# A change to a kernel

A Trainium2 kernel in Tile for eight cores. Each change is traced through the code before it is run; then its result is given, and at the end why.

## The inputs

From the reference program:

~~~python
D_MODEL = 1024
BATCH = 1
SEQ = 256
DEPTH = 1
DN_HEADS = 8
DN_HEAD_DIM = 128
DN_WIDTH = DN_HEADS * DN_HEAD_DIM
DN_CONV = 4
DN_CHUNK = 64
MOBA_HEADS = 8
MOBA_HEAD_DIM = 128
MOBA_WIDTH = MOBA_HEADS * MOBA_HEAD_DIM
MOBA_BLOCK = 256
MOBA_TOPK = 3
MOBA_QCHUNK = 16
REL_BUCKETS = 32
REL_MAX_DIST = 2048
N_BRANCH = 2
SPLITS = (3 * DN_WIDTH, DN_WIDTH, DN_HEADS, DN_HEADS, 3 * MOBA_WIDTH, MOBA_WIDTH, N_BRANCH * D_MODEL)
D_IN_PROJ = sum(SPLITS)
NORM_EPS = 1e-6
NEG_INF = -1e30
kernel_name = 'hybrid_deltanet_moba_block'
_drawn_inputs = setup_float32
def setup_float32(seed: int = 0) -> dict:
    key = jax.random.key(0)
    ks = jax.random.split(key, 12)
    f32 = jnp.float32
    x = jax.random.normal(ks[0], (BATCH, SEQ, D_MODEL), f32)
    norm_pre_w = 1.0 + 0.1 * jax.random.normal(ks[1], (D_MODEL,), f32)
    w_in = jax.random.normal(ks[2], (D_MODEL, D_IN_PROJ), f32) * D_MODEL ** -0.5
    b_gate = 0.1 * jax.random.normal(ks[3], (N_BRANCH * D_MODEL,), f32)
    conv_w = jax.random.normal(ks[4], (DN_CONV, 3 * DN_WIDTH), f32) * DN_CONV ** -0.5
    dn_a_log = jnp.log(jax.random.uniform(ks[5], (DN_HEADS,), f32, minval=1.0, maxval=16.0))
    dt = jnp.exp(jax.random.uniform(ks[6], (DN_HEADS,), f32, minval=math.log(1e-3), maxval=math.log(1e-1)))
    dn_dt_bias = dt + jnp.log(-jnp.expm1(-dt))
    dn_onorm_w = 1.0 + 0.1 * jax.random.normal(ks[7], (DN_HEAD_DIM,), f32)
    rel_bias = 0.5 * jax.random.normal(ks[8], (REL_BUCKETS, MOBA_HEADS), f32)
    w_branch = jax.random.normal(ks[9], (N_BRANCH, DN_WIDTH, D_MODEL), f32) * DN_WIDTH ** -0.5
    w_out = jax.random.normal(ks[10], (D_MODEL, D_MODEL), f32) * D_MODEL ** -0.5
    norm_post_w = 1.0 + 0.1 * jax.random.normal(ks[11], (D_MODEL,), f32)
    return {'x': x, 'norm_pre_w': norm_pre_w, 'w_in': w_in, 'b_gate': b_gate, 'conv_w': conv_w,
            'dn_a_log': dn_a_log, 'dn_dt_bias': dn_dt_bias, 'dn_onorm_w': dn_onorm_w,
            'rel_bias': rel_bias, 'w_branch': w_branch, 'w_out': w_out, 'norm_post_w': norm_post_w}
def setup_float32(seed=0):
    import zlib
    import numpy as np
    out = dict(_drawn_inputs(seed))
    spreads = {}
    factors = {}
    for name, (base, spread) in spreads.items():
        noise = np.random.default_rng([zlib.crc32(name.encode()), seed]).standard_normal(out[name].shape)
        drawn = base * np.exp(spread * noise) if base else spread * noise
        out[name] = __import__('jax').numpy.asarray(drawn.astype(out[name].dtype))
    for name, factor in factors.items():
        out[name] = (out[name] * factor).astype(out[name].dtype)
    return out
def setup_inputs():
    return {k: jnp.asarray(v).astype(jnp.bfloat16) for k, v in setup_float32(0).items()}
~~~

## The kernel

This version passes the check below.

~~~python
import math
import numpy as np
import ml_dtypes
from concourse import mybir, bass
from concourse.masks import make_identity
F32 = mybir.dt.float32
BF = mybir.dt.bfloat16
ALU = mybir.AluOpType
ACT = mybir.ActivationFunctionType
AX = mybir.AxisListType
SCALE = 128.0 ** -0.5
NEG = -1e30
def input_shard_spec():
    all8 = ("core_a", "core_b", "hbm")
    return {
        "rel_bias": (None, all8),
        "dn_a_log": (all8,),
        "dn_dt_bias": (all8,),
        "w_branch": (None, None, all8),
        "w_out": (None, all8),
        "norm_post_w": (all8,),
    }
def _consts():
    p = np.arange(128)[:, None]
    f = np.arange(128)[None, :]
    J = (p + f == 127).astype(np.float32)
    up = f > p
    m8 = up & (p // 8 == f // 8)
    m32 = up & (p // 32 == f // 32) & ~m8
    m128 = up & (p // 32 != f // 32)
    blocks = [("m8", -1.0 * m8), ("m32", -1.0 * m32), ("m128", -1.0 * m128), ("J", J)]
    off = {}
    o = 0
    for nme, b in blocks:
        off[nme] = o
        o += b.shape[1]
    main = np.concatenate([np.asarray(b, np.float32) for _, b in blocks], 1).astype(ml_dtypes.bfloat16)
    n = np.arange(384)
    dist = 255 - n
    d = np.maximum(dist, 1).astype(np.float32)
    large = 16 + (np.log(d / np.float32(16)) / np.float32(math.log(128.0)) * np.float32(16)).astype(np.int32)
    bkt = np.where(np.maximum(dist, 0) < 16, np.maximum(dist, 0), np.minimum(large, 31))
    E = np.zeros((33, 384), np.float32)
    for b in range(32):
        E[b] = ((bkt == b) & (dist >= 0))
    E[32] = np.where(dist < 0, NEG, 0.0)
    return main, off, E.astype(ml_dtypes.bfloat16)
def kernel(tc, ins, outs):
    nc = tc.nc
    x, w = ins["x"], ins["w_in"]
    cnp, off, enp = _consts()
    cd = nc.inline_tensor(cnp, name="cblk")
    cd = cd.ap() if hasattr(cd, "ap") else cd
    ed = nc.inline_tensor(enp, name="eblk")
    ed = ed.ap() if hasattr(ed, "ap") else ed
    EN = mybir.EngineType
    with tc.sbuf_pool(name="sb", bufs=1) as pool, tc.psum_pool(name="ps", bufs=1) as pp, \
            tc.manual_schedule(engines={EN.PE, EN.Activation, EN.DVE, EN.SP, EN.Pool}):
        cnt = [0]
        def sb(shape, dt=BF, name=None):
            cnt[0] += 1
            return pool.tile(shape, dt, name=name or f"t{cnt[0]}")
        def ps(tag, shape=(128, 512), dt=F32, bufs=None):
            cnt[0] += 1
            kw = {} if bufs is None else {"bufs": bufs}
            return pp.tile(list(shape), dt, name=f"p{cnt[0]}", tag=tag, **kw)
        def pj():
            return ps("pj", bufs=2)
        def ms_():
            return ps("m", bufs=2)
        V, A, P, T, S = nc.vector, nc.scalar, nc.gpsimd, nc.tensor, nc.sync
        def mm(out, lhsT, rhs, start=True, stop=True):
            T.matmul(out, lhsT=lhsT, rhs=rhs, start=start, stop=stop, skip_group_check=True)
        def f2(t_):
            return t_[:].rearrange("p a b -> p (a b)")
        xt = sb([128, 2, 1024])
        prm = sb([12, 128])
        prm2 = sb([3, 128])
        prn = sb([9, 128])
        wbd = sb([128, 8, 16])
        scb = sb([128, 2])
        rel = sb([33, 1])
        Ec = sb([33, 384])
        C = sb([128, cnp.shape[1]], BF, "C")
        for t in range(2):
            A.dma_start(out=xt[:, t, :], in_=x[0, 128 * t:128 * t + 128, :])
        A.dma_start(out=prn[0:8, :], in_=ins["norm_pre_w"].rearrange("(k p) -> k p", p=128))
        A.preload_act_table_set("natural_log_exp_and_others")
        pid = S.partition_id()
        def wslice(base):
            t_ = sb([128, 8, 128])
            S.dma_start(out=t_[:], in_=w[:, bass.ds(pid * 128 + base, 128)].rearrange("(k p) c -> p k c", p=128))
            return t_
        wk = wslice(1024)
        S.dma_start(out=wbd[:], in_=w[:, 4096:4112].rearrange("(k p) c -> p k c", p=128))
        S.dma_start(out=prm[0:12, :], in_=ins["conv_w"].rearrange("t (i c) -> (t i) c", i=3)[:, bass.ds(pid * 128, 128)])
        S.dma_start(out=scb[:, 1:2], in_=ins["dn_dt_bias"].rearrange("(o e) -> o e", o=1).broadcast_to([128, 1]))
        S.dma_start(out=scb[:, 0:1], in_=ins["dn_a_log"].rearrange("(o e) -> o e", o=1).broadcast_to([128, 1]))
        wq = wslice(0)
        S.dma_start(out=C[:], in_=cd[:, :])
        wv = wslice(2048)
        S.dma_start(out=rel[0:32, :], in_=ins["rel_bias"][:, :])
        S.dma_start(out=Ec[:], in_=ed[:, :])
        wqb = wslice(4112)
        wkb = wslice(5136)
        wvb = wslice(6160)
        row = sb([1, 384])
        hk = sb([128, 256])
        ra = row[:]
        def c(nme):
            return C[:, off[nme]:off[nme] + 128]
        wrm = sb([128, 256])
        V.memset(wrm[:], 0.0)
        idb_ = sb([128, 128])
        idb = idb_[:]
        V.memset(idb, 0.0)
        ones = sb([128, 128])
        V.memset(ones[:], 1.0)
        V.memset(rel[32:33, :], 1.0)
        epsc = sb([128, 1], F32)
        V.memset(epsc[:], 1e-6)
        NG = sb([128, 256])
        V.memset(NG[:], 0.0)
        vpid = V.partition_id()
        make_identity(nc, idb, nomemset=True)
        UU = sb([128, 3, 128])
        P.memset(f2(UU), 1.0)
        for i in (0, 2):
            P.affine_select(out=UU[:, i, :], in_=UU[:, i, :], compare_op=ALU.is_ge, fill=0.0, base=0, pattern=[[1, 128]], channel_multiplier=-1)
        P.affine_select(out=NG[:, 128:256], in_=NG[:, 128:256], compare_op=ALU.is_ge, fill=NEG, base=0, pattern=[[1, 128]], channel_multiplier=-1)
        phalf = sb([128, 2, 2], F32)
        P.memset(phalf[:, 0, :], 0.5)
        P.memset(phalf[:, 1, :], -0.5)
        eh = float(np.float32(ml_dtypes.bfloat16(1e-6)))
        epk = sb([128, 1])
        P.memset(epk[:], 0.0)
        P.memset(epk[0:2, :], 1e-6 - eh)
        P.memset(epk[0:1, :], eh)
        pads = []
        for i in range(3):
            pad = sb([128, 259])
            P.memset(pad[:, 0:3], 0.0)
            pads.append(pad)
        qpad, kpad, vpad = pads
        pw = ms_()
        def warm(n, cols=256):
            for i in range(n):
                mm(pw[:, 0:cols], wrm[:, 0:128], wrm[:, 0:cols])
        warm(11)
        ssq = sb([128, 2], F32)
        junk = sb([128, 1024])
        junk2 = sb([128, 1024])
        V.scalar_tensor_tensor(junk2[:], xt[:, 0, :], 1.0, xt[:, 0, :], op0=ALU.mult, op1=ALU.mult, accum_out=ssq[:, 0:1])
        A.activation(junk[:], xt[:, 1, :], ACT.Square, accum_out=ssq[:, 1:2])
        px = [ps("I%d" % h, (128, 2, 512), BF) for h in range(4)]
        def xtr(t):
            for k in range(8):
                T.transpose(px[k // 2][:, k % 2, 128 * t:128 * t + 128], xt[:, t, 128 * k:128 * k + 128], idb)
        pT = pj()
        pTb = pT[:].bitcast(BF)
        xtr(0)
        T.transpose(pTb[:, 0:8], prn[0:8, :], idb_[0:8, 0:8])
        xtr(1)
        npc = sb([128, 8], F32)
        V.tensor_copy(npc[:], pTb[:, 0:8])
        hT = sb([128, 8, 256])
        def hev(k, eng):
            if eng == "A":
                A.activation(hT[:, k, :], px[k // 2][:, k % 2, 0:256], ACT.Copy, scale=npc[:, k:k + 1])
            else:
                V.tensor_scalar(hT[:, k, :], px[k // 2][:, k % 2, 0:256], npc[:, k:k + 1], None, ALU.mult)
        lr = sb([128, 2], F32)
        r = sb([128, 2], F32)
        eac = sb([128, 2], F32)
        wsel = sb([128, 8, 2])
        dr = sb([128, 2, 128])
        wbv = wbd[:].rearrange("p k (w h) -> p k w h", w=2)
        A.activation(lr[:], ssq[:], ACT.Ln, scale=1.0 / 1024, bias=epsc[:])
        hev(4, "A")
        A.activation(r[:], lr[:], ACT.Exp, scale=-0.5)
        hev(6, "A")
        A.activation(dr[:, 1, :], idb, ACT.Copy, scale=r[:, 1:2])
        A.activation(eac[:], scb[:], ACT.Exp)
        for k in (0, 1, 2, 3, 5):
            hev(k, "V")
        V.tensor_scalar(wsel[:, :, 0:1], wbv[:, :, 0, bass.ds(vpid, 1)], -1.0, None, ALU.mult)
        V.tensor_copy(wsel[:, :, 1:2], wbv[:, :, 1, bass.ds(vpid, 1)])
        hev(7, "V")
        P.tensor_scalar(dr[:, 0, :], idb, r[:, 0:1], 1.0, ALU.mult, ALU.mult)
        pk = pj()
        pbd = ms_()
        prb = ps("I0")
        pTc = ps("I1", (128, 1024), BF)
        mm(pbd[:, 0:4], wrm[:, 0:128], wrm[:, 0:4], True, False)
        def bd(k, last=False):
            for t in range(2):
                mm(pbd[:, 2 * t:2 * t + 2], hT[:, k, 128 * t:128 * t + 128], wsel[:, k, :], False, last and t == 1)
        def pkm(k, first=False, last=False):
            mm(pk[:, 0:256], wk[:, k, :], hT[:, k, :], first, last)
        for k in (0, 1, 4, 2, 3):
            pkm(k, k == 0)
        T.transpose(pTc[:, 0:12], prm[0:12, :], idb_[0:12, 0:12])
        for k in (0, 1, 4, 2, 3, 5, 6, 7):
            bd(k, k == 7)
        for t in range(2):
            mm(prb[:, 128 * t:128 * t + 128], ones[:], dr[:, t, :])
        for k in (5, 6, 7):
            pkm(k, False, k == 7)
        GG0 = ps("I2")
        GG1 = ps("I3")
        mm(GG0[:, 0:128], idb, NG[:, 128:256], True, False)
        mm(GG1[:, 0:256], idb, NG[:, 0:256], True, False)
        pc = sb([128, 12], F32)
        V.tensor_scalar(pc[:], pTc[:, 0:12], 0.5, None, ALU.mult)
        dg = sb([128, 12, 128])
        def tap(i, j, eng):
            o_ = dg[:, 3 * j + i, :]
            s_ = pc[:, 3 * j + i:3 * j + i + 1]
            if eng is P:
                P.tensor_scalar(o_, idb, s_, 1.0, ALU.mult, ALU.mult)
            elif eng is V:
                V.tensor_scalar(o_, idb, s_, None, ALU.mult)
            else:
                A.activation(o_, idb, ACT.Copy, scale=s_)
        tap(1, 0, P)
        tap(1, 1, P)
        tap(1, 3, A)
        scf = sb([128, 1], F32)
        nea = sb([128, 1], F32)
        V.tensor_copy(scf[:], scb[:, 1:2])
        V.tensor_scalar(nea[:], eac[:, 0:1], -1.0, None, ALU.mult)
        zz = sb([128, 2, 2], F32)
        V.tensor_tensor(zz[:].rearrange("p w t -> p t w"), pbd[:, 0:4].rearrange("p (t w) -> p t w", t=2),
                        r[:].rearrange("p (t o) -> p t o", o=1).to_broadcast([128, 2, 2]), ALU.mult)
        ee = sb([128, 2, 2], F32)
        A.activation(f2(ee), f2(zz), ACT.Exp)
        rb = sb([128, 256], F32)
        A.copy(rb[:], prb[:, 0:256])
        rbb = sb([128, 256])
        el = sb([128, 2, 2], F32)
        nz = sb([128, 2], F32)
        V.tensor_scalar(el[:, 1, :], ee[:, 1, :], eac[:, 1:2], 1e18, ALU.mult, ALU.min)
        V.tensor_scalar(el[:, 0, :], ee[:, 0, :], 1e18, None, ALU.min)
        V.tensor_tensor(kpad[:, 3:259], pk[:, 0:256], rb[:], ALU.mult)
        V.tensor_scalar(nz[:], zz[:, 1, :], scf[:], nea[:], ALU.add, ALU.mult)
        tap(1, 2, V)
        lz = sb([128, 2, 2], F32)
        A.activation(f2(lz), f2(el), ACT.Ln, bias=1.0)
        A.preload_act_table_set("exp_and_others")
        hN = sb([128, 8, 256])
        for k in (7, 6, 5):
            P.tensor_tensor(hN[:, k, :], hT[:, k, :], rb[:], ALU.mult)
        def hn(k):
            V.tensor_tensor(hN[:, k, :], hT[:, k, :], rbb[:], ALU.mult)
        g = sb([128, 2], F32)
        ghl = sb([128, 2, 2])
        V.scalar_tensor_tensor(g[:], lz[:, 1, :], nea[:], nz[:], op0=ALU.mult, op1=ALU.min)
        V.scalar_tensor_tensor(ghl[:, 0, :], lz[:, 1, :], nea[:], nz[:], op0=ALU.mult, op1=ALU.min)
        lb = sb([128, 2], F32)
        V.tensor_tensor(lb[:], lz[:, 0, :], zz[:, 0, :], ALU.max)
        V.tensor_tensor(ghl[:, 1, :], g[:], ghl[:, 0, :], ALU.subtract)
        V.tensor_copy(rbb[:], rb[:])
        hn(0)
        def projmm(p_, wt, h_, ks=range(8), first=0, last=7):
            for k in ks:
                mm(p_[:, 0:256], wt[:, k, :], h_[:, k, :], k == first, k == last)
        def convmm(p_, pad, i):
            for tap_ in range(4):
                mm(p_[:, 256:512], dg[:, 3 * tap_ + i, :], pad[:, tap_:tap_ + 256], tap_ == 0, tap_ == 3)
        pq = pj()
        projmm(pq, wq, hT, range(0, 5))
        convmm(pk, kpad, 1)
        gb = lambda a, t: ghl[:, a, t:t + 1].to_broadcast([128, 128])
        pgc = ms_()
        projmm(pq, wq, hT, range(5, 6))
        for t in range(2):
            for a in range(2):
                mm(pgc[:, t:t + 1], UU[:, 0, :], ghl[:, a, t:t + 1], a == 0, a == 1)
        for a in range(2):
            mm(GG0[:, 0:128], gb(a, 0), UU[:, 0, :], False, a == 1)
        for a in range(2):
            mm(GG1[:, 128:256], gb(a, 1), UU[:, 2, :], False, False)
            mm(GG1[:, 0:128], gb(a, 0), ones[:], False, False)
            mm(GG1[:, 0:128], gb(a, 1), UU[:, 2, :], False, a == 1)
        projmm(pq, wq, hT, range(6, 8))
        ngc = sb([128, 2], F32)
        V.scalar_tensor_tensor(ngc[:], pgc[:, 0:2], -1.0, lb[:], op0=ALU.mult, op1=ALU.subtract)
        th = sb([128, 256], F32)
        A.activation(th[:], pk[:, 256:512], ACT.Tanh)
        D = sb([128, 384])
        A.activation(D[:, 0:128], GG0[:, 0:128], ACT.Exp, bias=ngc[:, 0:1])
        A.activation(D[:, 256:384], GG1[:, 128:256], ACT.Exp, bias=ngc[:, 1:2])
        A.activation(D[:, 128:256], GG1[:, 0:128], ACT.Exp, bias=ngc[:, 0:1])
        D8 = sb([128, 2, 128])
        P.tensor_tensor(D8[:, 0, :], D[:, 0:128], c("m8"), ALU.mult)
        P.tensor_tensor(D8[:, 1, :], D[:, 256:384], c("m8"), ALU.mult)
        P.tensor_tensor(hN[:, 4, :], hT[:, 4, :], rb[:], ALU.mult)
        kT = sb([128, 256])
        V.scalar_tensor_tensor(kT[:], th[:], 1.0, pk[:, 256:512], op0=ALU.add, op1=ALU.mult)
        hn(1)
        ksq = sb([128, 256])
        V.tensor_tensor(ksq[:], kT[:], kT[:], ALU.mult)
        hn(2)
        hn(3)
        pS = ps("I1")
        pv = ps("I0")
        po_ = (7, 0, 6, 1, 5, 2, 3, 4)
        mm(pS[:, 0:128], kT[:, 0:128], kT[:, 0:128])
        mm(pS[:, 256:384], kT[:, 128:256], kT[:, 128:256])
        mm(pS[:, 128:256], kT[:, 0:128], kT[:, 128:256])
        projmm(pv, wv, hN, po_[0:1], 7, 4)
        pss = ms_()
        for t in range(2):
            mm(pss[:, t:t + 1], ones[:], epk[:], True, False)
            mm(pss[:, t:t + 1], ksq[:, 128 * t:128 * t + 128], ones[:, 0:1], False, True)
        prow = ms_()
        mm(prow[0:1, 0:384], rel[:], Ec[:, 0:384])
        A.copy(row[:], prow[0:1, 0:384])
        projmm(pv, wv, hN, po_[1:8], 7, 4)
        wzb = wslice(7184)
        S.dma_start(out=hk[:], in_=bass.AP(tensor=ra.tensor, offset=ra.offset, ap=[[ra.ap[0][0], 1], [1, 128], [1, 256]]))
        S.dma_start(out=prm2[0:1, :], in_=ins["dn_onorm_w"].rearrange("(o e) -> o e", o=1))
        S.dma_start(out=prm2[1:3, :], in_=ins["b_gate"].rearrange("(i c) -> i c", i=2)[:, bass.ds(pid * 128, 128)])
        wza = wslice(3072)
        wg1 = wslice(9232)
        wg0 = wslice(8208)
        def kload(t_, ap):
            S.dma_start(out=t_[:], in_=ap.rearrange("(k p) c -> p k c", p=128))
            return t_
        wb1 = kload(sb([128, 8, 128]), ins["w_branch"][1])
        wb0 = kload(sb([128, 8, 128]), ins["w_branch"][0])
        wo = kload(sb([128, 8, 128]), ins["w_out"])
        wpb = sb([128, 128])
        S.dma_start(out=wpb[:], in_=ins["norm_post_w"].rearrange("(o e) -> o e", o=1).broadcast_to([128, 128]))
        cd_ = sb([128, 2], F32)
        cj = sb([128, 2], F32)
        V.reciprocal(cj[:], pss[:, 0:2])
        NT = sb([128, 384])
        blk = [0, 256]
        QQ = sb([128, 2, 2, 128])
        M32 = [sb([128, 128]) for _ in range(2)]
        M128 = [sb([128, 128]) for _ in range(2)]
        X1T = [sb([128, 128]) for _ in range(2)]
        for ch in range(2):
            V.scalar_tensor_tensor(QQ[:, ch, 1, :], pS[:, blk[ch]:blk[ch] + 128], cj[:, ch:ch + 1], D8[:, ch, :], op0=ALU.mult, op1=ALU.mult)
            P.tensor_tensor(X1T[ch][:], QQ[:, ch, 1, :], idb, ALU.add)
        for ch in range(2):
            V.transpose(QQ[:, ch, 0, :], QQ[:, ch, 1, :])
        V.tensor_copy(cd_[:], pss[:, 0:2])
        A.copy(vpad[:, 3:259], pv[:, 0:256])
        Sc = sb([128, 384])
        A.activation(Sc[:, 0:256], pS[:, 0:256], ACT.Copy, scale=cj[:, 0:1])
        A.activation(Sc[:, 256:384], pS[:, 256:384], ACT.Copy, scale=cj[:, 1:2])
        kn = sb([128, 2], F32)
        cv = [sb([128, 256], F32) for _ in range(4)]
        def masks():
            V.tensor_tensor(NT[:], Sc[:], D[:], ALU.mult)
            for ch in range(2):
                P.tensor_tensor(M32[ch][:], NT[:, blk[ch]:blk[ch] + 128], c("m32"), ALU.mult)
            for j in (2, 3):
                P.tensor_scalar(cv[j][:], vpad[:, j:j + 256], pc[:, 3 * j + 2:3 * j + 3], 1.0, ALU.mult, ALU.mult)
            P.tensor_tensor(cv[2][:], cv[2][:], cv[3][:], ALU.add)
        def m128(ch):
            P.tensor_tensor(M128[ch][:], NT[:, blk[ch]:blk[ch] + 128], c("m128"), ALU.mult)
        yb = sb([128, 2, 128])
        vs = sb([128, 2, 128])
        N21 = sb([128, 128])
        AT = sb([128, 384])
        qss = sb([128, 2], F32)
        qsr = sb([128, 2], F32)
        zsa = sb([128, 256], F32)
        gt = [sb([128, 256], F32) for _ in range(2)]
        pc2 = sb([128, 3], F32)
        pobl, zbl = [], []
        def filler():
            pqb = ms_()
            projmm(pqb, wqb, hN, range(0, 2))
            yield
            masks()
            V.tensor_tensor(qpad[:, 3:259], pq[:, 0:256], rb[:], ALU.mult)
            projmm(pqb, wqb, hN, range(2, 7))
            qbT = sb([128, 256])
            yield
            projmm(pqb, wqb, hN, range(7, 8))
            A.activation(qbT[:], pqb[:, 0:256], ACT.Copy, scale=SCALE)
            for j in (0, 1, 3):
                tap(0, j, V)
            pkb = ms_()
            projmm(pkb, wkb, hN, range(0, 4))
            yield
            projmm(pkb, wkb, hN, range(4, 8))
            V.tensor_scalar(cv[0][:], vpad[:, 0:256], pc[:, 2:3], None, ALU.mult)
            kbT = sb([128, 256])
            tap(0, 2, A)
            A.copy(kbT[:], pkb[:, 0:256])
            yield
            V.scalar_tensor_tensor(cv[1][:], vpad[:, 1:257], pc[:, 5:6], cv[0][:], op0=ALU.mult, op1=ALU.add)
            m128(0)
            P.tensor_tensor(cv[3][:], cv[1][:], cv[2][:], ALU.add)
            m128(1)
            P.tensor_tensor(kn[:], cd_[:], phalf[:, 0, :], ALU.pow)
            convmm(pq, qpad, 0)
            thq = sb([128, 256], F32)
            A.activation(thq[:], pq[:, 256:512], ACT.Tanh)
            yield
            qT = sb([128, 256])
            V.scalar_tensor_tensor(qT[:], thq[:], 1.0, pq[:, 256:512], op0=ALU.add, op1=ALU.mult)
            qsq = sb([128, 256])
            P.tensor_tensor(qsq[:], qT[:], qT[:], ALU.mult)
            psc = ms_()
            mm(psc[:, 0:128], c("J"), hk[:, 128:256], True, False)
            mm(psc[:, 0:128], qbT[:, 0:128], kbT[:, 0:128], False, True)
            mm(psc[:, 128:384], c("J"), hk[:], True, False)
            mm(psc[:, 128:384], qbT[:, 128:256], kbT[:], False, True)
            yield
            nmx = [sb([128, 1], F32) for _ in range(2)]
            V.reduce_max(nmx[0][:], psc[:, 0:128], axis=AX.X, negate=True)
            V.reduce_max(nmx[1][:], psc[:, 128:384], axis=AX.X, negate=True)
            thv = sb([128, 256], F32)
            A.activation(thv[:], cv[3][:], ACT.Tanh)
            sm = sb([128, 2], F32)
            Pm = sb([128, 384])
            A.activation(Pm[:, 0:128], psc[:, 0:128], ACT.Exp, bias=nmx[0][:], accum_out=sm[:, 0:1])
            pvb = pj()
            def vbmm(t, ks=range(8)):
                for k in ks:
                    mm(pvb[:, 128 * t:128 * t + 128], hN[:, k, 128 * t:128 * t + 128], wvb[:, k, :], k == 0, k == 7)
            vbmm(0)
            yield
            vT = sb([128, 256])
            V.scalar_tensor_tensor(vT[:], thv[:], 1.0, cv[3][:], op0=ALU.add, op1=ALU.mult)
            A.activation(Pm[:, 128:384], psc[:, 128:384], ACT.Exp, bias=nmx[1][:], accum_out=sm[:, 1:2])
            pA = ms_()
            mm(pA[:, 0:256], kT[:, 0:128], qT[:])
            mm(pA[:, 256:384], kT[:, 128:256], qT[:, 128:256])
            pvt = ps("pj", (128, 1024), BF, bufs=2)
            T.transpose(pvt[:, 256:384], NT[:, 128:256], idb)
            T.transpose(pvt[:, 384:387], prm2[0:3, :], idb_[0:3, 0:3])
            V.tensor_copy(N21[:], pvt[:, 256:384])
            V.scalar_tensor_tensor(AT[:, 0:256], pA[:, 0:256], cj[:, 0:1], D[:, 0:256], op0=ALU.mult, op1=ALU.mult)
            vbmm(1, range(0, 3))
            yield
            for t in range(2):
                T.transpose(pvt[:, 128 * t:128 * t + 128], vT[:, 128 * t:128 * t + 128], idb)
            vbmm(1, range(3, 6))
            for t in range(2):
                mm(pA[:, 384 + t:385 + t], qsq[:, 128 * t:128 * t + 128], ones[:, 0:1])
            V.tensor_scalar(qss[:], pA[:, 384:386], 128 * 128e-6, 128 * 128e-12, ALU.mult, ALU.add)
            P.tensor_tensor(qsr[:], qss[:], phalf[:, 0, :], ALU.pow)
            for t in range(2):
                A.activation(vs[:, t, :], pvt[:, 128 * t:128 * t + 128], ACT.Copy, scale=kn[:, t:t + 1])
            yield
            rsm = sb([128, 2], F32)
            V.reciprocal(rsm[:], sm[:])
            dsm = sb([128, 2, 128])
            for t in range(2):
                P.tensor_scalar(dsm[:, t, :], idb, rsm[:, t:t + 1], 1.0, ALU.mult, ALU.mult)
            vbmm(1, range(6, 8))
            vb = sb([128, 2, 128])
            A.copy(f2(vb), pvb[:, 0:256])
            pza = ms_()
            projmm(pza, wza, hN, range(0, 3))
            yield
            projmm(pza, wza, hN, range(3, 6))
            yield
            V.scalar_tensor_tensor(AT[:, 256:384], pA[:, 256:384], cj[:, 1:2], D[:, 256:384], op0=ALU.mult, op1=ALU.mult)
            projmm(pza, wza, hN, range(6, 8))
            thza = sb([128, 256], F32)
            pPT = ms_()
            yield
            A.activation(thza[:], pza[:, 0:256], ACT.Tanh, scale=0.5)
            yield
            PT = sb([128, 384])
            pzb = pj()
            projmm(pzb, wzb, hN, range(0, 1))
            yield
            projmm(pzb, wzb, hN, range(1, 7))
            V.tensor_scalar(pc2[:, 0:1], pvt[:, 384:385], 0.5 * 128.0 ** 0.5, None, ALU.mult)
            V.tensor_scalar(pc2[:, 1:3], pvt[:, 385:387], 0.5, None, ALU.mult)
            def zs(t):
                sl = slice(128 * t, 128 * t + 128)
                V.scalar_tensor_tensor(zsa[:, sl], thza[:, sl], 1.0, pza[:, sl], op0=ALU.add, op1=ALU.mult)
            zs(0)
            yield
            zs(1)
            yield
            projmm(pzb, wzb, hN, range(7, 8))
            thzb = sb([128, 256], F32)
            A.activation(thzb[:], pzb[:, 0:256], ACT.Tanh, scale=0.5)
            mm(pPT[:, 0:128], Pm[:, 0:128], dsm[:, 0, :])
            mm(pPT[:, 128:256], Pm[:, 128:256], dsm[:, 1, :])
            mm(pPT[:, 256:384], Pm[:, 256:384], dsm[:, 1, :])
            A.copy(PT[:], pPT[:, 0:384])
            pg = [ps("I1"), ms_()]
            projmm(pg[0], wg0, hN, range(0, 2))
            yield
            projmm(pg[0], wg0, hN, range(2, 4))
            pob = pj()
            pobl.append(pob)
            mm(pob[:, 0:256], vb[:, 0, :], PT[:, 0:256], True, False)
            mm(pob[:, 128:256], vb[:, 1, :], PT[:, 256:384], False, True)
            zb2 = sb([128, 256], F32)
            V.scalar_tensor_tensor(zb2[:], thzb[:], 1.0, pzb[:, 0:256], op0=ALU.add, op1=ALU.mult)
            zbl.append(zb2)
            projmm(pg[0], wg0, hN, range(4, 8))
            A.activation(gt[0][:], pg[0][:, 0:256], ACT.Tanh, scale=0.5, bias=pc2[:, 1:2])
            projmm(pg[1], wg1, hN)
            A.activation(gt[1][:], pg[1][:, 0:256], ACT.Tanh, scale=0.5, bias=pc2[:, 2:3])
            A.preload_act_table_set("natural_log_exp_and_others")
            yield
        def ybmul(t):
            V.scalar_tensor_tensor(yb[:, t, :], pobl[0][:, 128 * t:128 * t + 128], 0.5, zbl[0][:, 128 * t:128 * t + 128], op0=ALU.mult, op1=ALU.mult)
        fgen = filler()
        def fill():
            next(fgen, None)
        fill()
        yb_all = [sb([128, 8, 128]) for _ in range(2)]
        ya_all = [sb([128, 8, 128]) for _ in range(2)]
        m_all = [sb([128, 8, 128]) for _ in range(2)]
        s_all = [sb([128, 8, 2], F32) for _ in range(2)]
        fin_all = [sb([128, 8, 128]) for _ in range(2)]
        fo = sb([128, 2, 1024])
        mg = [sb([128, 128]) for _ in range(2)]
        m1 = [sb([128, 128], F32) for _ in range(2)]
        m0 = [sb([128, 128], F32) for _ in range(2)]
        fss = [sb([128, 2], F32) for _ in range(2)]
        ow = [sb([128, 128]) for _ in range(2)]
        REP = "R p f -> S p R f"
        coll = tc.collective(replica_groups=[list(range(8))],
                           shared_outs=[a_[:] for l_ in (yb_all, ya_all, m_all, s_all, fin_all) for a_ in l_], sems=10)
        cc = coll.__enter__()
        sem = list(cc.sems)
        def bcast(i, dst, src):
            return (sem[i], cc.remote_dma_broadcast_einops(dst[:], src, remote_sem=sem[i], repeat=REP), dst)
        def land(h_):
            cc.wait_inc(h_[0], h_[1], acquire=[h_[2][:]])
        def pair(ch, bank, L0, R0, L1, R1, out):
            p_ = ps("I%d" % (bank + ch))
            mm(p_[:, 0:128], L0, R0)
            mm(p_[:, 128:256], L1, R1)
            if ch == 0:
                V.tensor_copy(f2(out), p_[:, 0:256])
            else:
                A.copy(f2(out), p_[:, 0:256])
        def ystep(XT, Wm, WT, YT, B):
            py = [ps("I%d" % ch) for ch in range(2)]
            for ch in range(2):
                mm(py[ch][:, 0:128], idb, XT[ch], True, False)
            for ch in range(2):
                mm(py[ch][:, 0:128], Wm[ch], XT[ch], False, True)
                pb_ = ps("I%d" % (2 + ch))
                mm(pb_[:, 0:128], WT[ch], Wm[ch])
                A.copy(YT[ch][:], py[ch][:, 0:128])
                V.tensor_tensor(B[ch][:], pb_[:, 0:128], idb, ALU.add)
        two = range(2)
        t128 = lambda: [sb([128, 128]) for _ in two]
        t256 = lambda: [sb([128, 2, 128]) for _ in two]
        Q2 = t256()
        for ch in two:
            pair(ch, 2, QQ[:, ch, 1, :], QQ[:, ch, 0, :], QQ[:, ch, 0, :], QQ[:, ch, 1, :], Q2[ch])
        fill()
        YT, B = t128(), t128()
        ystep([X1T[ch][:] for ch in two], [Q2[ch][:, 0, :] for ch in two], [Q2[ch][:, 1, :] for ch in two], YT, B)
        fill()
        Xc = t256()
        for ch in two:
            pair(ch, 0, YT[ch][:], B[ch][:], B[ch][:], YT[ch][:], Xc[ch])
        fill()
        for lv, MT in enumerate((M32, M128)):
            W = t256()
            for ch in two:
                pair(ch, 2, MT[ch][:], Xc[ch][:, 0, :], Xc[ch][:, 0, :], MT[ch][:], W[ch])
            fill()
            YT, B = t128(), t128()
            ystep([Xc[ch][:, 1, :] for ch in two], [W[ch][:, 0, :] for ch in two], [W[ch][:, 1, :] for ch in two], YT, B)
            fill()
            if lv == 0:
                Xc = t256()
                for ch in two:
                    pair(ch, 0, YT[ch][:], B[ch][:], B[ch][:], YT[ch][:], Xc[ch])
            else:
                TT = t128()
                for ch in two:
                    p_ = ps("I%d" % ch)
                    mm(p_[:, 0:128], B[ch][:], YT[ch][:])
                    V.tensor_copy(TT[ch][:], p_[:, 0:128])
            fill()
        pu = ps("I2")
        mm(pu[:, 0:128], TT[0][:], vs[:, 0, :])
        pK = ps("I3")
        mm(pK[:, 0:128], N21[:], TT[1][:])
        po = [ps("I1")]
        V.tensor_copy(po[0][:, 128:129], qsr[:, 0:1])
        u1 = sb([128, 128])
        V.tensor_copy(u1[:], pu[:, 0:128])
        KT = sb([128, 128])
        A.activation(KT[:], pK[:, 0:128], ACT.Copy, scale=-1.0)
        fill()
        pu2 = ps("I0")
        po.append(ps("I2"))
        mm(pu2[:, 0:128], TT[1][:], vs[:, 1, :], True, False)
        mm(po[0][:, 0:128], AT[:, 0:128], u1[:])
        mm(pu2[:, 0:128], KT[:], u1[:], False, True)
        fill()
        V.tensor_copy(po[1][:, 128:129], qsr[:, 1:2])
        u2 = sb([128, 128])
        V.tensor_copy(u2[:], pu2[:, 0:128])
        ob_ = sb([128, 2, 128])
        oss = sb([128, 2], F32)
        ojk = sb([128, 129])
        fjk = sb([128, 4, 64])
        orr = sb([128, 2], F32)
        dor = sb([128, 2, 128])
        ya = [sb([128, 128]) for _ in range(2)]
        pya = [ps("I0"), ps("I3")]
        def o_sq(t):
            A.activation(ojk[:], po[t][:, 0:129], ACT.Square, accum_out=oss[:, t:t + 1])
            P.tensor_tensor(orr[:, t:t + 1], oss[:, t:t + 1], phalf[:, 1, 0:1], ALU.pow)
            if t == 0:
                fill()
            A.copy(ob_[:, t, :], po[t][:, 0:128])
        def o_d(t):
            V.tensor_scalar(dor[:, t, :], idb, orr[:, t:t + 1], None, ALU.mult)
            mm(pya[t][:, 0:128], ob_[:, t, :], dor[:, t, :])
        def o_y(t):
            V.scalar_tensor_tensor(ya[t][:], pya[t][:, 0:128], pc2[:, 0:1], zsa[:, 128 * t:128 * t + 128], op0=ALU.mult, op1=ALU.mult)
        o_sq(0)
        fill()
        mm(po[1][:, 0:128], AT[:, 128:256], u1[:], True, False)
        mm(po[1][:, 0:128], AT[:, 256:384], u2[:], False, True)
        o_sq(1)
        fill()
        o_d(0)
        fill()
        o_y(0)
        ha = [bcast(0, ya_all[0], ya[0][:])]
        fill()
        o_d(1)
        fill()
        o_y(1)
        ha.append(bcast(2, ya_all[1], ya[1][:]))
        hb = []
        for t in range(2):
            ybmul(t)
            hb.append(bcast(1 + 2 * t, yb_all[t], yb[:, t, :]))
        hm = [None, None]
        for t in range(2):
            land(ha[t])
            pa = ms_() if t == 0 else ps("I2")
            for k in range(8):
                mm(pa[:, 0:128], wb0[:, k, :], ya_all[t][:, k, :], k == 0, k == 7)
            V.scalar_tensor_tensor(m0[t][:], gt[0][:, 128 * t:128 * t + 128], 1.0, pa[:, 0:128], op0=ALU.add, op1=ALU.mult)
        for t in range(2):
            land(hb[t])
            pb = ps("I%d" % t)
            for k in range(8):
                mm(pb[:, 0:128], wb1[:, k, :], yb_all[t][:, k, :], k == 0, k == 7)
            V.scalar_tensor_tensor(m1[t][:], gt[1][:, 128 * t:128 * t + 128], 1.0, pb[:, 0:128], op0=ALU.add, op1=ALU.mult)
            V.tensor_tensor(mg[t][:], m0[t][:], m1[t][:], ALU.add)
            hm[t] = bcast(4 + t, m_all[t], mg[t][:])
        hs_ = [None, None]
        hf = [None, None]
        for t in range(2):
            land(hm[t])
            pout = [ps("I%d" % (2 * t + h)) for h in range(2)]
            for h in range(2):
                sl = slice(64 * h, 64 * h + 64)
                for k in range(8):
                    mm(pout[h][:, 0:64], m_all[t][:, k, :], wo[:, k, sl], k == 0, k == 7)
                A.activation(fjk[:, 2 * t + h, :], pout[h][:, 0:64], ACT.Square, scale=0.5, accum_out=fss[t][:, h:h + 1])
                V.scalar_tensor_tensor(ow[t][:, sl], pout[h][:, 0:64], 0.5, wpb[:, sl], op0=ALU.mult, op1=ALU.mult)
            hs_[t] = bcast(6 + t, s_all[t], fss[t][:])
            hf[t] = bcast(8 + t, fin_all[t], ow[t][:])
        a0, b0, a1 = 512, 768, 512
        fr = []
        def fscale(t):
            land(hs_[t])
            fsum = sb([128, 1], F32)
            V.reduce_sum(fsum[:], s_all[t][:].rearrange("p r h -> p (r h)"), axis=AX.X)
            fl = sb([128, 1], F32)
            A.activation(fl[:], fsum[:], ACT.Ln, scale=1.0 / 1024, bias=epsc[:])
            fr.append(sb([128, 1], F32))
            A.activation(fr[t][:], fl[:], ACT.Exp, scale=-0.5)
        o2 = [fin_all[t][:].rearrange("p r e -> p (r e)") for t in range(2)]
        def fstt(t, lo, hi):
            V.scalar_tensor_tensor(fo[:, t, lo:hi], o2[t][:, lo:hi], fr[t][:], xt[:, t, lo:hi], op0=ALU.mult, op1=ALU.add)
        def fact(t, lo, eng):
            os_ = sb([128, 1024 - lo])
            A.activation(os_[:], o2[t][:, lo:1024], ACT.Copy, scale=fr[t][:])
            return lambda: eng.tensor_tensor(fo[:, t, lo:1024], os_[:], xt[:, t, lo:1024], ALU.add)
        fscale(0)
        land(hf[0])
        fact(0, b0, P)()
        fscale(1)
        fstt(0, 0, a0)
        fstt(0, a0, b0)
        land(hf[1])
        v1 = fact(1, a1, V)
        fstt(1, 0, a1)
        v1()
        coll.__exit__(None, None, None)
        for q_, t, lo, hi in ((S, 0, 0, a0), (S, 0, a0, b0), (A, 0, b0, 1024), (S, 1, 0, a1), (S, 1, a1, 1024)):
            q_.dma_start(out=outs[0][0][128 * t:128 * t + 128, lo:hi], in_=fo[:, t, lo:hi])
~~~

## The check

Each version is built for the chip and then run in the instruction-level simulator with its race detector on. The run must end, and the outputs must be finite and agree with the reference within bounds. A version can fail by a data race, a semaphore race, a deadlock, NaN or inf, wrong values, a read of memory that it has not written, or a refusal by the build. The simulator fills memory that was never written with NaN and refuses most reads of bytes that still belong to an earlier tile. Tile gives a tile its slot at its first write; tiles of one tag take their slots in the order in which the code first writes them, while other ready work may be reordered; a deadlock over slots is found when the kernel is built.

## Change 1, to the kernel above

~~~diff
--- before.py
+++ after.py
@@ -97,8 +97,8 @@
         S.dma_start(out=scb[:, 1:2], in_=ins["dn_dt_bias"].rearrange("(o e) -> o e", o=1).broadcast_to([128, 1]))
         S.dma_start(out=scb[:, 0:1], in_=ins["dn_a_log"].rearrange("(o e) -> o e", o=1).broadcast_to([128, 1]))
         wq = wslice(0)
+        wv = wslice(2048)
         S.dma_start(out=C[:], in_=cd[:, :])
-        wv = wslice(2048)
         S.dma_start(out=rel[0:32, :], in_=ins["rel_bias"][:, :])
         S.dma_start(out=Ec[:], in_=ed[:, :])
         wqb = wslice(4112)
@@ -304,11 +304,11 @@
         hn(3)
         pS = ps("I1")
         pv = ps("I0")
-        po_ = (7, 0, 6, 1, 5, 2, 3, 4)
+        projmm(pv, wv, hT, range(0, 2))
         mm(pS[:, 0:128], kT[:, 0:128], kT[:, 0:128])
         mm(pS[:, 256:384], kT[:, 128:256], kT[:, 128:256])
         mm(pS[:, 128:256], kT[:, 0:128], kT[:, 128:256])
-        projmm(pv, wv, hN, po_[0:1], 7, 4)
+        projmm(pv, wv, hT, range(2, 3))
         pss = ms_()
         for t in range(2):
             mm(pss[:, t:t + 1], ones[:], epk[:], True, False)
@@ -316,7 +316,7 @@
         prow = ms_()
         mm(prow[0:1, 0:384], rel[:], Ec[:, 0:384])
         A.copy(row[:], prow[0:1, 0:384])
-        projmm(pv, wv, hN, po_[1:8], 7, 4)
+        projmm(pv, wv, hT, range(3, 8))
         wzb = wslice(7184)
         S.dma_start(out=hk[:], in_=bass.AP(tensor=ra.tensor, offset=ra.offset, ap=[[ra.ap[0][0], 1], [1, 128], [1, 256]]))
         S.dma_start(out=prm2[0:1, :], in_=ins["dn_onorm_w"].rearrange("(o e) -> o e", o=1))
@@ -347,7 +347,6 @@
         for ch in range(2):
             V.transpose(QQ[:, ch, 0, :], QQ[:, ch, 1, :])
         V.tensor_copy(cd_[:], pss[:, 0:2])
-        A.copy(vpad[:, 3:259], pv[:, 0:256])
         Sc = sb([128, 384])
         A.activation(Sc[:, 0:256], pS[:, 0:256], ACT.Copy, scale=cj[:, 0:1])
         A.activation(Sc[:, 256:384], pS[:, 256:384], ACT.Copy, scale=cj[:, 1:2])
@@ -357,9 +356,6 @@
             V.tensor_tensor(NT[:], Sc[:], D[:], ALU.mult)
             for ch in range(2):
                 P.tensor_tensor(M32[ch][:], NT[:, blk[ch]:blk[ch] + 128], c("m32"), ALU.mult)
-            for j in (2, 3):
-                P.tensor_scalar(cv[j][:], vpad[:, j:j + 256], pc[:, 3 * j + 2:3 * j + 3], 1.0, ALU.mult, ALU.mult)
-            P.tensor_tensor(cv[2][:], cv[2][:], cv[3][:], ALU.add)
         def m128(ch):
             P.tensor_tensor(M128[ch][:], NT[:, blk[ch]:blk[ch] + 128], c("m128"), ALU.mult)
         yb = sb([128, 2, 128])
@@ -377,17 +373,21 @@
             projmm(pqb, wqb, hN, range(0, 2))
             yield
             masks()
-            V.tensor_tensor(qpad[:, 3:259], pq[:, 0:256], rb[:], ALU.mult)
             projmm(pqb, wqb, hN, range(2, 7))
             qbT = sb([128, 256])
             yield
+            V.tensor_tensor(vpad[:, 3:259], pv[:, 0:256], rb[:], ALU.mult)
             projmm(pqb, wqb, hN, range(7, 8))
             A.activation(qbT[:], pqb[:, 0:256], ACT.Copy, scale=SCALE)
             for j in (0, 1, 3):
                 tap(0, j, V)
+            for j in (2, 3):
+                P.tensor_scalar(cv[j][:], vpad[:, j:j + 256], pc[:, 3 * j + 2:3 * j + 3], 1.0, ALU.mult, ALU.mult)
+            P.tensor_tensor(cv[2][:], cv[2][:], cv[3][:], ALU.add)
             pkb = ms_()
             projmm(pkb, wkb, hN, range(0, 4))
             yield
+            V.tensor_tensor(qpad[:, 3:259], pq[:, 0:256], rb[:], ALU.mult)
             projmm(pkb, wkb, hN, range(4, 8))
             V.tensor_scalar(cv[0][:], vpad[:, 0:256], pc[:, 2:3], None, ALU.mult)
             kbT = sb([128, 256])
~~~

### Trace

1. The diff in order.
 - `wv = wslice(2048)` is issued before the load of `C`.
 - `po_` goes. `pv` (tag `I0`) is accumulated from `hT`, not `hN`, in k groups 0-1, 2, 3-7, the first group placed before the `pS` products.
 - `A.copy(vpad[:, 3:259], pv[:, 0:256])` before the filler goes.
 - `masks()` loses its three GpSimd instructions on `cv[2]`, `cv[3]`.
 - In the filler, `vpad` is now written by VectorE from `pv` and `rb` after the second `yield`, the `cv` work follows it, and the `qpad` write moves behind the third `yield`.

2. Load order. `wv` and `C` are separate tiles, each with one writer on the same issuing queue. Swapping the issues changes no bytes, and each reader depends on its own tile. Closed.

3. Are the values of `pv` still right? Before, hN = hT·rb, with rb one factor per token column, the same on all partitions (`ones` times `dr`). The product contracts over partitions and k, so the factor can be applied to the output columns: `pv[:, 0:256]` times `rb[:]`. Both are [128, 256], with one PSUM and one SBUF input, which VectorE may take. Values agree.

4. Accumulation flags. `projmm(pv, wv, hT, range(0, 2))` has first=0, last=7: k=0 starts, k=1 to 6 add, k=7 stops. The `pS`, `pss` and `prow` matmuls in between lie in other tags, thus other banks, so no start clears the written bits of `I0`. The former `I0` tile `prb` was read by `A.copy(rb[:], prb[:, 0:256])` long before. Closed.

5. Who reads `vpad` and `cv` first? `cv[3]` and `cv[2]` read `vpad` after its new write in the same segment; `cv[0]` reads it one segment later; `cv[3] = cv[1] + cv[2]` one further. Columns 0:3 come from the memset. `qpad` is written in segment 4 and `convmm(pq, qpad, 0)` is in segment 5. No read of unwritten bytes in trace order.

6. Does holding `pq` longer hurt tag `pj` (bufs=2)? The sequence begins pT, pk, pq, pvb. `pvb` takes the slot of `pk`, whose last read is in `kT`. The `pq` read in `thq`/`qT` was already later than `qpad`. Closed.

7. Does holding `pv` longer hurt tag `I0`? `px`, `prb`, `pv` share it, and `bufs=1` gives one slot. The calls of `fill()` run as follows. Call 1, right after its definition, ends at the first `yield` (pqb k 0-1). Then `pair(ch, 2, ...)` uses `I2`, `I3`. Call 2 runs `masks()` and pqb k 2-6, ending at the second `yield`. Then comes the first `ystep`: `py = [ps("I%d" % ch) for ch in range(2)]`, first written by `mm(py[ch][:, 0:128], idb, XT[ch], True, False)`. Only call 3, after that `ystep`, emits `V.tensor_tensor(vpad[:, 3:259], pv[:, 0:256], rb[:], ALU.mult)`.

8. So `py[0]` needs the `I0` slot, and the slot is free only after every access of `pv`, the `vpad` write included. Can VectorE reach that instruction first? `tc.manual_schedule` names PE, Activation, DVE, SP and Pool, so each keeps the order written. On VectorE, between `NT` and the `vpad` write, stand `V.tensor_tensor(B[ch][:], pb_[:, 0:128], idb, ALU.add)` for ch 0 and 1. `B[0]` reads `pb_` from `mm(pb_[:, 0:128], WT[ch], Wm[ch])`, which TensorE issues after `mm(py[0], ...)`. The Trainium skill says matmuls start and complete in program order and that VectorE's queue is strict FIFO.

9. The ring: TensorE's `py[0]` matmul waits for release of `pv`; that waits for the `vpad` write; that stands behind `B[0]` on VectorE; `B[0]` waits for the `pb_` matmul, behind `py[0]` on TensorE. In the earlier version the read of `pv` was ScalarE's copy ahead of call 1, so the slot was free. `I1` has no such trouble: `pS` is last read by `Sc`, ahead of the filler.

10. Weighing: arithmetic, flags and first writes hold. The slot cycle over `I0` is independent of timing and would be met while slots are assigned. It could be escaped if VectorE work were hoisted against the written order, which the manual schedule speaks against. The forecast is a deadlock.

Verdict before the run: it deadlocks (chance of passing: 5 in 100).

### Result

The version deadlocked.

~~~text
concourse.bass_interp.DeadlockException: Deadlock detected!
Tile p143_483 (needed by I-485, InstMatmult from kernel.py::73) is waiting for a slot of tag 'I0' of pool 'ps' (bufs=1); all of that tag's slots are held by p75_358.
If the tiles on a line above must be live at the same time, raise bufs= for their tag or give some of them another tag.
Core 0, ins I-486, InstMatmult from kernel.py::73 deadlocked waiting for instruction I-485, InstMatmult from kernel.py::73 to start in instruction I-486
Core 0, ins I-487, InstMatmult from kernel.py::73 deadlocked waiting for instruction I-485, InstMatmult from kernel.py::73 to start in instruction I-487
Core 0, ins I-490, InstTensorCopy from kernel.py::553 deadlocked waiting for instruction I-487, InstMatmult from kernel.py::73 to complete in instruction I-490
Core 0, ins I-491, InstTensorTensor from kernel.py::554 deadlocked waiting for instruction I-489, InstMatmult from kernel.py::73 to complete in instruction I-491
Core 0, ins I-495, InstTensorCopy from kernel.py::553 deadlocked waiting for instruction I-492, InstMatmult from kernels/tile_own_
~~~

## Trying a fix

Steps 7 to 9 found this fault: I-485 is the first `py[0]` matmul (p143_483), p75_358 is `pv`, and I-491 is the `B[0]` add of line 554. The `vpad` write must precede that add, in fill call 2. The message is cut in I-495's line.

~~~diff
--- before.py
+++ after.py
@@ -375,7 +375,7 @@
             masks()
             projmm(pqb, wqb, hN, range(2, 7))
+            V.tensor_tensor(vpad[:, 3:259], pv[:, 0:256], rb[:], ALU.mult)
             qbT = sb([128, 256])
             yield
-            V.tensor_tensor(vpad[:, 3:259], pv[:, 0:256], rb[:], ALU.mult)
             projmm(pqb, wqb, hN, range(7, 8))
             A.activation(qbT[:], pqb[:, 0:256], ACT.Copy, scale=SCALE)
~~~

VectorE now reads `pv` after `NT` and before both `B` adds, and the `pv` matmuls precede everything it waits for, so `I0` is released. The `cv` work still follows the write. The later `qpad` read of `pq` ends before `thq` and `qT`, so `pj` gains no cycle. No tile or byte is added. A second fault hidden by the deadlock is the remaining risk, and it looks small. Chance of passing: 93 in 100.

The patched version passed the check.

The run confirms that reading `pv` before the `B` adds removes the deadlock; the patched version was not run on a chip. The patch cures the fault and gives up only the write's place behind the second `yield`. "The `vpad` write must precede that add, in fill call 2" is too narrow: it would also precede the add in call 1, or ahead of the filler, where the removed ScalarE copy stood. The words "the `pv` matmuls precede everything it waits for" are wrong: the `vpad` write waits for the `pv` matmuls themselves and for `rb`, which is made before them. What matters is that these, and all that the work ahead of the write on VectorE needs, are issued ahead of the `py[0]` matmul.

## Why change 1 failed

The deciding rule is stated in the check: a tile takes its slot at its first write. With `bufs=1` that write must await the last access of the holder. Where `manual_schedule` names the engines, that access must therefore not stand, on its own engine, behind work that needs the waiting write or work queued behind it. Before the change `A.copy(vpad[:, 3:259], pv[:, 0:256])`, ahead of every `fill()`, protected these lines.

On a chip. The build stops while the instructions are being ordered, so no program exists and nothing reaches a chip.

The trace in hindsight. Steps 7 to 9 decided it. The open doubt in step 10, whether VectorE work might be hoisted past the written order, is settled: it was not.

The patched version keeps the `hT` accumulation of `pv`, its scaling by `rb`, the early `wv` load, the late `cv[2]` and `cv[3]` work and the late `qpad` write. Its pass supports steps 2 to 6.

To carry over. When the last read of a tile is moved into interleaved filler code under a manual schedule, find the first write that needs its slot (with `bufs=1`, that of the next tile of the tag) and check that the read is issued before any instruction on its engine that depends on that write or on work queued behind it.
